# A change to a kernel

A Trainium2 kernel in raw Bass. Each change is traced through the code before it is run; then its result is given, and at the end why.

## The inputs

From the reference program:

~~~python
D_MODEL = 1024
BATCH = 1
SEQ = 512
DEPTH = 1
CTX_LEN = 256
GRID_W = 64
NORM_EPS = 1e-6
RW_HEAD = 64
RW_HEADS = D_MODEL // RW_HEAD
RW_DIM = RW_HEADS * RW_HEAD
RW_DECAY_LORA = 64
RW_AAA_LORA = 64
RW_GATE_LORA = 128
RW_GN_EPS = 64e-5
RW_COLS = 3 * RW_DIM + 2 * RW_DECAY_LORA + 2 * RW_AAA_LORA + RW_GATE_LORA
RW_SPLITS = (RW_DIM, 2 * RW_DIM, 3 * RW_DIM, 3 * RW_DIM + 2 * RW_DECAY_LORA, 3 * RW_DIM + 2 * RW_DECAY_LORA + 2 * RW_AAA_LORA)
SSM_DIM = 2 * D_MODEL
SSM_HEAD = 64
SSM_HEADS = SSM_DIM // SSM_HEAD
SSM_GROUPS = 4
SSM_HPG = SSM_HEADS // SSM_GROUPS
SSM_STATE = 128
SSM_CONV = 5
SSM_CHUNK = 128
SSM_BC = SSM_GROUPS * SSM_STATE
SSM_CONV_DIM = SSM_DIM + 2 * SSM_BC
SSM_COLS = SSM_DIM + SSM_CONV_DIM + 2 * SSM_HEADS
GATE_COLS = 2 * D_MODEL
N_IN = RW_COLS + SSM_COLS + GATE_COLS
IN_SPLITS = (RW_COLS, RW_COLS + SSM_COLS)
N_EXPERTS = 16
EXPERT_FF = 1024
EC_CAPACITY = 2
F32 = jnp.float32
RET_HEADS = 4
RET_DK = 128
GDN_HEADS = 4
GDN_DK = 128
def setup_inputs(seed=0):
    out = dict(first_inputs(seed))
    for name, value in second_inputs(seed + 1).items():
        if name != "x":
            out[name + "_2"] = value
    return out
def setup_inputs(seed=0):
    import zlib
    import numpy as np
    out = dict(_drawn_inputs(seed))
    spreads = {}
    factors = {'norm2_post': 7.26,
     'rw_w2': 2.853,
     'rw_a0': 2.948,
     'rw_ln_w': 5.894,
     'rw_ln_b': 4.918,
     'ssm_conv_b': 2.711,
     'ssm_d': 4.277,
     'ssm_norm': 3.924,
     'mod_b_2': 3.171,
     'norm_mix_w_2': 6.648,
     'gdn_a_log_2': 3.306,
     'gdn_norm_w_2': 8.0,
     'norm_ffn_w_2': 4.952,
     'b_group_2': 7.866,
     'b_router_2': 27.464}
    for name, (base, spread) in spreads.items():
        noise = np.random.default_rng([zlib.crc32(name.encode()), seed]).standard_normal(out[name].shape)
        drawn = base * np.exp(spread * noise) if base else spread * noise
        out[name] = jnp.asarray(drawn.astype(out[name].dtype))
    for name, factor in factors.items():
        out[name] = (out[name] * factor).astype(out[name].dtype)
    return out
~~~

## The kernel

This version passes the check below. Parts that the changes do not touch are left out, as marked.

~~~python
from contextlib import ExitStack, contextmanager
import numpy as np
import concourse.bass as bass
from concourse import mybir
F32 = mybir.dt.float32
U32 = mybir.dt.uint32
ALU = mybir.AluOpType
ACT = mybir.ActivationFunctionType
AX = mybir.AxisListType
P = 128
D = 1024
KC = D // P
SEQ, CTX = 512, 256
NT = CTX + SEQ
# ... lines 15 to 18 left out
RW_C = 64
RW_NCH = NT // RW_C
RW_CC = CTX // RW_C
PAIRS = D // P
NPAR = 16
NE = 16
SLOTS = 96
# ... lines 26 to 68 left out
    at, where = 0, {}
    for name, a in parts.items():
        where[name] = (at, at + a.shape[1])
# ... lines 72 to 82 left out
    where = {name: (P * n, P * n + P) for n, name in enumerate(parts)}
# ... lines 84 to 86 left out
def free_copies(ap, n):
    return ap.unsqueeze(2).broadcast_to([ap.shape[0], ap.shape[1], n])
def per_unit(ap, n):
    return ap.unsqueeze(1).broadcast_to([ap.shape[0], n, ap.shape[1]])
# ... lines 91 to 102 left out
    halves = lambda k: ((slice(CTX, NT), 0), (slice(0, CTX), 1))
# ... lines 104 to 107 left out
        bias, g = sb("op_bias", [P, 2 * KC]), sb("op_g", [P, KC])
# ... lines 109 to 113 left out
        ps = keep.enter_context(nc.psum_tensor("op_ps", [P, 8, 512], F32, allow_name_mangling=True))
# ... lines 115 to 276 left out
def rwkv(nc, cst, hT, xw, xa, xg, w, slabs, lora, pars, ya_dram, mods):
    NU = 2 * RW_NCH
    cs, mod_a, mod_b = mods
    ident, fold, halves = cst("ident"), cst("fold"), cst("halves")
    MU, W0, A0, KK, KA, RK, LNW, LNB = 0, 6, 8, 10, 11, 12, 13, 14
    MW, SLOTS = 320, 2
# ... lines 283 to 285 left out
    rows = lambda h: slice(64 * h, 64 * h + 64)
    cols = lambda x: slice(64 * x, 64 * x + 64)
    quad = lambda q: slice(4 * q, 4 * q + 4)
    eight = lambda g: slice(8 * g, 8 * g + 8)
    quarter = lambda x: slice(32 * x, 32 * x + 32)
    of_dir = lambda d: slice(RW_NCH * d, RW_NCH * d + RW_NCH)
    is_ctx = lambda q: q % 3 == 0
    chunks = lambda a: a.rearrange("p (c v) -> p c v", v=64)
    with ExitStack() as keep:
        sb = lambda name, shape: keep.enter_context(nc.sbuf_tensor(name, shape, F32))
        lws = sb("rw_lw", [P, 2, 2, P])
# ... lines 297 to 300 left out
        kc, vc, rc = sb("rw_k", [P, NT]), sb("rw_v", [P, NT]), sb("rw_r", [P, SEQ])
        kk, qq, ee, e1 = (sb(f"rw_{n}", [P, NT]) for n in ("kk", "q", "e", "e1"))
        sgs, aas = sb("rw_sg", [P, 2, NT]), sb("rw_a", [P, 2, NT])
        norm = sb("rw_norm", [P, 2, 12])
        kr = sb("rw_kr", [P, NU, P])
        bk = sb("rw_bk", [P, NU, P])
        tk = sb("rw_tk", [P, NU, 2, 256])
        kx = sb("rw_kx", [P, NU, P])
        xt = sb("rw_xt", [P, NU, 64])
        mid = sb("rw_mid", [P, NU, 32])
        diag = sb("rw_diag", [P, 32, 32])
# ... lines 312 to 315 left out
        ksum = sb("rw_ksum", [P, SEQ])
# ... lines 317 to 325 left out
        ps = keep.enter_context(nc.psum_tensor("rw_ps", [P, 8, 512], F32))
# ... lines 327 to 337 stand in the diff
        def mod_parts(c):
            for g, r0, r1, lo, hi, at in mod_stores:
                m, first = (mod_a, (c + 4) * 512 + at) if at < 512 else (mod_b, c * 768 + at - 512)
                yield mrow[32 * g + r0:32 * g + r1, lo:hi], m[1][:, first:first + hi - lo].broadcast_to([r1 - r0, hi - lo]), m[2][0:r1 - r0, first:first + hi - lo]
        with stage(nc) as (s, block, _):
            scan_done = [s.scan_done0, s.scan_done1]
            state_ready = [s.state_ready0, s.state_ready1]
# ... lines 345 to 394 left out
            def _(pool):
# ... lines 396 to 398 left out
                for c in range(PAIRS):
                    if c:
                        pool.wait_ge(s.far_done, c)
                        pool.wait_ge(s.xt_ready, 12 * c - 4)
                        pool.wait_ge(s.turned, 2 * c)
                    pool.memset(diag[:, :, NU:32], 0.0).then_inc(s.diag_padded, 1)
                    pool.memset(xb[:, :, :], 0.0).then_inc(s.xb_zero, 1)
                    pool.wait_ge(s.xb_zero, c + 1)
# ... lines 407 to 433 stand in the diff
                    n = KC * c + k
# ... lines 435 to 437 left out
                    for g in range(4):
                        mm = pe.matmul(ps[quarter(g), MOD, 0:MW], cond[:, k, :], mw[:, k % SLOTS, MW * g:MW * g + MW], start=k == 0, stop=k == KC - 1)
# ... lines 440 to 451 stand in the diff
                        for h in range(2):
                            r = rows(h)
                            mm = pe.matmul(ps[r, YT, cols(x)], t1[r, x, :], ident[r, r], start=True, stop=True)
                    mm.then_inc(s.y_turned, 1)
# ... lines 456 to 495 stand in the diff
                    pe.wait_ge(s.tokens_kept, 6 * c + 6)
# ... lines 497 to 501 left out
                def join_first(c):
                    pe.wait_ge(s.turned, 2 * c + 1)
                    pe.wait_ge(s.rhs_kept, 3 * c + 2)
                    for u in range(NU):
                        for h in range(2):
                            lo, hi = quarter(2 * h), quarter(2 * h + 1)
                            bank = 7 if u < 16 else 4
                            mm = pe.matmul(ps[hi, bank, 32 * (u % 16):32 * (u % 16) + 32], mid[lo, u, :], by_row[lo, u, :], start=True, stop=True)
                    mm.then_inc(s.mid_done, 1)
                def join_second(c):
                    pe.wait_ge(s.turned, 2 * c + 2)
                    pe.wait_ge(s.mid_kept, 4 * c + 4)
                    for u in range(NU):
                        for h in range(2):
                            lo, hi = quarter(2 * h), quarter(2 * h + 1)
                            at = slice(32 * (u % RW_NCH), 32 * (u % RW_NCH) + 32)
# ... lines 518 to 522 left out
                def wu(c, q):
                    if q >= 2:
                        pe.wait_ge(s.wu_kept, 6 * c + q - 1)
                    for x in range(4):
                        for h in range(2):
                            u = 4 * q + x
                            mm = pe.matmul(ps[rows(h), 4 + q % 2, P * x:P * x + P], xt[rows(h), u, :], kx[rows(h), u, :], start=True, stop=True)
                    mm.then_inc(s.wu_done, 1)
# ... lines 531 to 552 stand in the diff
                        if step > 1:
                            pe.wait_ge(state_ready[d], 10 * c + step - 1)
                        if step + 1 < RW_NCH:
# ... lines 556 to 567 stand in the diff
                                mm = pe.matmul(ps[rows(h), Y, cols(order[d][step] - RW_CC)], tk[rows(h), u, 1, 0:64], state(d, step)[rows(h), :],
                                               start=False, stop=end, skip_group_check=True)
                            if end:
                                mm.then_inc(s.y_done, 1)
                for c in range(-1, PAIRS):
                    core, p = c >= 0, c + 1
                    prep = p < PAIRS
                    if core:
                        pe.wait_ge(s.shifted_v, c + 1)
# ... lines 577 to 602 stand in the diff
                        keys(c, 2)
                    if prep:
                        project_part(1, 0, 6, 8)
                        pe.wait_ge(s.gates, 4 * p + 4)
# ... lines 607 to 642 left out
                    for q in range(6):
# ... lines 644 to 647 left out
                        if prep:
                            if q == 2:
# ... lines 650 to 665 stand in the diff
                        if prep and step <= 4:
                            project_part(2, 1, 2 * step - 2, 2 * step)
                turn_y(LAST)
# ... lines 669 to 680 stand in the diff
                def factors(p, d):
                    act.wait_ge(s.exponents, 2 * p + d + 1)
                    if d == 0:
                        act.wait_ge(s.kk_summed, p + 1)
                        act.activation(e1[:, :], qq[:, :], ACT.Exp, scale=-KAPPA).then_inc(s.first_exp, 1)
                    else:
                        act.activation(e1[:, :], ee[:, :], ACT.Exp, scale=KAPPA).then_inc(s.first_exp, 1)
# ... lines 688 to 702 stand in the diff
                    act.activation(st[:, 2, :], st[:, 2, :], ACT.Sqrt).then_inc(s.deviation, 1)
                def keep_wu(c, q):
                    act.wait_ge(s.wu_done, 6 * c + q + 1)
# ... lines 706 to 713 stand in the diff
                    par = pars2[:, p % 2, :]
                    if core:
# ... lines 716 to 744 stand in the diff
                            act.wait_ge(s.rhs_done, 3 * c + g + 1)
                            act.copy(kx[:, eight(g), 64:P], chunks(ps[:, 4 + g, :])).then_inc(s.rhs_kept, 1)
                        act.wait_ge(s.turned, 2 * c + 1)
                        for x in range(4):
                            act.copy(xt[quarter(x), of_dir(1), quarter(x % 2)], by_row[quarter(x), of_dir(1), :]).then_inc(s.xt_ready, 1)
# ... lines 750 to 772 left out
                    if prep:
                        act.wait_ge(s.norm_inverse, p + 1)
                        wide = norm[:, 0, :].unsqueeze(2).broadcast_to([P, 12, 64])
                        act.copy(kk[:, :].rearrange("p (t c) -> p t c", c=64), wide).then_inc(s.norm_wide, 1)
# ... lines 777 to 783 stand in the diff
                            keep_wu(c, q)
                    if prep:
                        factors(p, 1)
                        act.activation(half[:, :, :], half[:, :, :], ACT.Exp, scale=-KAPPA).then_inc(s.halved, 1)
# ... lines 788 to 791 left out
            def _(dve):
                dve.wait_ge(s.cleared, 3)
                dve.tensor_copy(cond[:, :, 0:3], cs[:, :, :]).then_inc(s.cond_set, 1)
# ... lines 795 to 812 stand in the diff
                    for j in range(31):
# ... lines 814 to 822 left out
                    dve.transpose(by_col[:, :, :].rearrange("p u i -> p i u"), xb[:, :, :]).then_inc(s.turned, 1)
                def neighbours(p, j, part, dst, u, n):
                    dve.wait_ge(s.named(f"centred{j}{part}"), p + 1)
                    par = pars2[:, p % 2, :]
# ... lines 827 to 833 stand in the diff
                    link(dve.tensor_scalar(half[:, d, :], q3[:, :, RW_C - 1], 0.5, None, ALU.mult))
                    link(dve.tensor_tensor(q3, q3, free_copies(half[:, d, :], RW_C), ALU.subtract))
# ... lines 836 to 842 stand in the diff
                    link(dve.scalar_tensor_tensor(aa, aa, 1.0, kc[:, :], ALU.add, ALU.mult))
                    if d == 0:
                        dve.tensor_copy(ksum[:, :], aa[:, CTX:NT]).then_inc(s.ksum_started, 1)
# ... lines 846 to 848 left out
                def fill(p, d):
# ... lines 850 to 856 left out
                    dve.wait_ge(s.shifted_r, p + 1)
# ... lines 858 to 864 stand in the diff
                    ins.then_inc(s.mr_kept, 1)
# ... lines 866 to 870 left out
                for c in range(-1, PAIRS):
                    core, p = c >= 0, c + 1
                    prep = p < PAIRS
                    par = pars2[:, p % 2, :]
# ... lines 875 to 878 left out
                    if core:
                        dve.wait_ge(s.bonus_done, c + 1)
# ... lines 881 to 887 stand in the diff
                    if core:
                        dve.wait_ge(s.mod_bias, NMOD * (c + 1))
                        dve.wait_ge(s.mod_used, KC * (c + 1))
# ... lines 891 to 897 stand in the diff
                        dve.wait_ge(s.norm_root, p + 1)
                        dve.reciprocal(norm[:, 0, :], norm[:, 1, :]).then_inc(s.norm_inverse, 1)
                    if core:
# ... lines 901 to 910 stand in the diff
                    if core:
                        keep_mr(c, 3)
                        dve.wait_ge(s.mr_kept, 6 * c + 4)
# ... lines 914 to 918 left out
                    if prep:
# ... lines 920 to 929 stand in the diff
# ... lines 930 to 979 left out
SSM_H, SSM_G, SSM_C = 32, 4, 128
HPG = SSM_H // SSM_G
NCH = NT // SSM_C
CCH = CTX // SSM_C
GW = HPG * 64
# ... lines 985 to 1004 left out
def ssm_branch(nc, cst, hT, hTp, dt_slab, dt_bias, a_log, tok, ssq, blocks, z_slabs, pars, dcoef, gains, yb_dram, cum_dram, w, wz, gate_slabs):
# ... lines 1006 to 1008 left out
    A, B, T, ST, YI, IN = (0, 1), 2, 3, (4, 5), 6, 7
# ... lines 1010 to 1015 left out
        par = sb("sg_par", [P, SSM_G, 36])
# ... lines 1017 to 1026 left out
        xw = sb("sg_xw", [P, 2, GW])
# ... lines 1028 to 1035 left out
        ps = keep.enter_context(nc.psum_tensor("sg_ps", [P, 8, 512], F32))
        DT, CUM, ACROSS = 4, (5, 6), (7, 4)
        wdt = zs[:, 0, :].rearrange("p (k n) -> p k n", k=KC)
        bias, alog = zs[:, 1, 0:64], zs[:, 1, 64:128]
# ... lines 1040 to 1483 left out
        ps = keep.enter_context(nc.psum_tensor("mg_ps", [P, 8, 512], F32))
# ... lines 1485 to 1551 left out
def settle(nc, cst, source, rows, norm, x_in, x_out, cols, head, lg, xT=None, xn_dram=None, xn_keep=None, x_keep=None, ahead=()):
    NTT, H, KB = SEQ // P, 2, 8
    STEPS = ((0, 0), (1, 0), (0, 1), (1, 1), (2, 0), (2, 1), (3, 0), (3, 1))
    step_of = {th: n for n, th in enumerate(STEPS)}
    m, slabs, left, right = source
# ... lines 1557 to 1572 left out
        place = lambda t: t % xn.shape[1]
        ssy, ssx, ry, rx = sb("se_ssy", [P, NTT, H]), sb("se_ssx", [P, NTT, H]), sb("se_ry", [P, NTT]), sb("se_rx", [P, NTT])
        sc, g = sb("se_sc", [P, KC]), sb("se_g", [P, KC])
        ps = keep.enter_context(nc.psum_tensor("se_ps", [P, 8, 512], F32, allow_name_mangling=True))
# ... lines 1577 to 1782 left out
CAP = 2 * SEQ // NE
EX_RING = 8
def choice_experts(nc, cst, lg, positions, idx, scat, xn_dram, a_col, sh_col, ring, spare, early, w_slabs, ye):
    PER, REG, SPARE = 12, len(ring), len(spare)
    FIRST = REG + SPARE
    NTT, PAIRS_E, ROUNDS = SEQ // P, NE // 2, CAP // 8
# ... lines 1789 to 1794 left out
        at = sb("ct_at", [NE, CAP], U32)
        best = sb("ct_best", [NE, 2, 2, CAP])
        place = sb("ct_place", [P, 2, PAIRS_E])
# ... lines 1798 to 1803 left out
        ps = keep.enter_context(nc.psum_tensor("ex_ps", [P, 8, 512], F32, allow_name_mangling=True))
# ... lines 1805 to 1952 left out
        bias = sb("gd_bias", [P, H])
        alog = sb("gd_alog", [P, H])
        x, u, v, z = (sb(n, [P, CH2, H]) for n in ("gd_x", "gd_u", "gd_v", "gd_z"))
        ps = keep.enter_context(nc.psum_tensor("gd_ps", [P, 2, 512], F32, allow_name_mangling=True))
# ... lines 1957 to 2011 left out
    at = lambda h, a, c: tok[:, a, c, h:h + 1]
# ... lines 2013 to 2018 left out
        par = sb("mh_par", [P, HEADS, 16])
# ... lines 2020 to 2029 left out
        turned = sb("mh_turned", [P, 3, SEQ])
# ... lines 2031 to 2038 left out
        nothing = sb("mh_nothing", [P, D])
        ps = keep.enter_context(nc.psum_tensor("mh_ps", [P, 8, 512], F32))
# ... lines 2041 to 2233 left out
                def gates(h, n):
                    t, dst = n % 4, (gate_r, gate_g)[n // 4 - 1]
                    i = 8 * h + n - 4
                    act.wait_ge(s.token_major, 12 * h + n + 1)
                    act.activation(dst[:, t, :], ps[:, 4 + t, 0:256], ACT.Silu)
                    if i >= 2:
                        act.wait_ge(s.gated, i - 1)
                    act.activation(sg[:, n % 2, :], ps[:, 4 + t, 256:512], ACT.Sigmoid).then_inc(s.token_kept, 1)
# ... lines 2242 to 2495 left out
        ps = keep.enter_context(nc.psum_tensor("rt_ps", [P, 2, 512], F32, allow_name_mangling=True))
        landed, rows = before
# ... lines 2498 to 2573 left out
    both = [slice(64 * b, 64 * b + 64) for b in range(2)]
    quarter = [slice(32 * n, 32 * n + 32) for n in range(4)]
# ... lines 2576 to 2578 left out
    U, UQ, T, XT, Y = (0, 1), (2, 7), 3, 4, 6
# ... lines 2580 to 2593 left out
        ps = keep.enter_context(nc.psum_tensor("ge_ps", [P, 8, 512], F32, allow_name_mangling=True))
# ... lines 2595 to 2883 left out
    halves = lambda w: f(np.stack([slab(w, 512 * n, 512 * n + 512) for n in range(w.shape[1] // 512)]))
# ... lines 2885 to 2956 left out
              xw, xa, xg = (rw.enter_context(nc.sbuf_tensor(n, [P, NT], F32)) for n in ("xw", "xa", "xg"))
# ... lines 2958 to 3008 left out
            rows = [nc.sbuf_tensor(name, shape, F32, side="right") for name, shape in (("x4", [P, 4, D]), ("gate4", [P, D]), ("gate_q", [P, 512]), ("orow4", [P, D]))]
# ... lines 3010 to 3036 left out
~~~

## The check

Each version is built for the chip and then run in the instruction-level simulator with its race detector on. The run must end, and the outputs must be finite and agree with the reference within bounds. A version can fail by a data race, a semaphore race, a deadlock, NaN or inf, wrong values, a read of memory that it has not written, or a refusal by the build. The simulator fills memory that was never written with NaN and refuses most reads of bytes that still belong to an earlier tile. The race detector takes semaphore waits and drains, with what follows from them, as order. Queue order serves between TensorE's matmuls and transposes, except in the row-tile case below; on another engine it does not order a compute instruction's write after an earlier compute instruction's read, whatever the distance. It also counts as data races, when nothing orders them, two engines on one PSUM bank and 32-partition quadrant, reads included; two matmuls from different row tiles of one tiling mode into one bank and quadrant; and two Pool instructions in which different Q7 cores both read or both write the same 16 partitions, the cores being counted from each operand's start partition. A wait on an engine's compute instruction covers its earlier compute instructions. Most reads of SBUF or PSUM bytes last written under another tensor's name are refused, padding included.

## Change 1, to the kernel above

~~~diff
--- before.py
+++ after.py
@@ -327,11 +327,18 @@
         facs = fac[:, :, :].rearrange("p d c -> p (d c)")
         state = lambda d, step: kx[:, unit(d, 0), 0:64] if step == 1 else kx[:, unit(d, step), 64:P]
         token_cut = lambda a, lo=0: a.rearrange("p (c t) -> p c t", t=RW_C)[:, lo:, :]
-        XW, XA, XC = 1, 2, 3
-        SCAN, Y, MOD, GATE, YT = (7, 0), 4, 1, 5, 4
+        XS, XC = (1, 0), 3
+        SCAN, Y, MOD, GATE, YT = (7, 2), 4, 1, 5, 4
         PRODUCTS = (0, 1, 3, 5, 6, 8, 10)
-        NEAR = (2, 1, 0)
-        product_bank = lambda q: 4 if q else NEAR[0]
+        NEAR = ((2, 3), (0, 1))
+        crossed = lambda u: u // 2 % 2
+        place = lambda h, u: rows(h ^ crossed(u))
+        by_four = lambda lo, n: [lo + i + x for i in range(0, n, 4) for x in (0, 2, 1, 3)]
+        first_product = lambda q: 4 if q else 0
+        two_banks = lambda bank: ps[:, bank:bank + 2, :].rearrange("p b (x m) -> p (b x) m", m=256)
+        twelve = lambda banks: banks[:, :, 0:384].rearrange("p b (a y n) -> p a b y n", a=3, y=2)
+        split = lambda a: a.rearrange("p (a b y) n -> p a b y n", b=2, y=2)
+        straight_y = [(j, d) for j in (0, 1, 4, 5) for d in range(2)]
         halved = lambda a: a.rearrange("p (d u) n -> p d u n", d=2)
         mod_stores = [(0, 0, 2, 0, 320, 0), (1, 0, 2, 0, 192, 320), (1, 2, 3, 192, 320, 512), (2, 2, 3, 0, 320, 640), (3, 2, 3, 0, 320, 960)]
         NMOD = 16 * len(mod_stores)
@@ -407,27 +414,30 @@
                     pool.memset(xb[:, :, :].rearrange("p i c -> p (i c)")[:, 0:1024:33], -1.0).then_inc(s.xb_set, 1)
             @block.tensor
             def _(pe):
-                where = {(1, 0): ps[:, 0, :], (1, 1): ps[:, 3, 0:256], (2, 0): ps[:, 1, :], (2, 1): ps[:, 3, 256:512], (0, 0): ps[:, 2, :]}
+                where = {(1, 0): ps[:, 2, :], (1, 1): ps[:, 3, 0:256], (2, 0): ps[:, 1, :], (2, 1): ps[:, 3, 256:512], (0, 0): ps[:, 0, :]}
                 def project_part(j, part, k0, k1):
                     for k in range(k0, k1):
                         tokens = hT[:, k, CTX:NT] if part == 0 else hT[:, k, 0:CTX]
                         mm = pe.matmul(where[j, part], w[:, k, P * j:P * j + P], tokens, start=k == 0, stop=k == KC - 1)
                     if k1 == KC:
                         mm.then_inc(s.named(f"projected{j}{part}"), 1)
-                def lora_products(p, d):
-                    for j, src in enumerate((xw, xa)):
-                        pe.matmul(ps[:, (XW, XA)[j], :], lws[rows(d), p % 2, j, :], src[rows(d), CTX:NT], start=True, stop=True)
-                        mm = pe.matmul(ps[:, XC, CTX * j:CTX * j + CTX], lws[rows(d), p % 2, j, :], src[rows(d), 0:CTX], start=True, stop=True)
-                    mm.then_inc(s.lora_done, 1)
+                def lora_products(p, j):
+                    src = (xw, xa)[j]
+                    left = [lws[rows(d), p % 2, j, :] for d in range(2)]
+                    pe.matmul(ps[:, XS[0], :], left[0], src[rows(0), CTX:NT], start=True, stop=True)
+                    pe.matmul(ps[:, XC, CTX:2 * CTX], left[1], src[rows(1), 0:CTX], start=True, stop=True).then_inc(s.lora_half, 1)
+                    pe.matmul(ps[:, XS[1], :], left[1], src[rows(1), CTX:NT], start=True, stop=True)
+                    pe.wait_ge(s.lora_half, 2 * p + j + 1)
+                    pe.matmul(ps[:, XC, 0:CTX], left[0], src[rows(0), 0:CTX], start=True, stop=True).then_inc(s.lora_done, 1)
                 def kk_sums(p):
                     pe.wait_ge(s.kk_squared, p + 1)
                     for t in range(6):
-                        mm = pe.matmul(ps[:, 0, 2 * t:2 * t + 2], e1[:, P * t:P * t + P], halves[:, 0:P:64], start=True, stop=True)
+                        mm = pe.matmul(ps[:, 2, 2 * t:2 * t + 2], e1[:, P * t:P * t + P], halves[:, 0:P:64], start=True, stop=True)
                     mm.then_inc(s.kk_summed, 1)
                 def kk_spread(p):
                     pe.wait_ge(s.norm_wide, p + 1)
                     for t in range(6):
-                        out = ps[:, 3, P * t:P * t + P] if t < 2 else ps[:, 0, P * (t - 2):P * (t - 2) + P]
+                        out = ps[:, 3, P * t:P * t + P] if t < 2 else ps[:, 2, P * (t - 2):P * (t - 2) + P]
                         mm = pe.transpose(out, kk[:, P * t:P * t + P], ident)
                     mm.then_inc(s.norm_spread, 1)
                 def modulate(c, k):
@@ -440,12 +450,14 @@
                     mm.then_inc(s.mod_used, 1)
                 def near(c, d):
                     pe.wait_ge(s.filled, 2 * c + d + 1)
+                    if c:
+                        pe.wait_ge(state_ready[1], 10 * c)
                     left, right = (kr, bk) if d else (bk, kr)
-                    for u in range(RW_NCH * d, RW_NCH * d + RW_NCH):
+                    for u in by_four(RW_NCH * d, RW_NCH):
+                        at = u % RW_NCH // 4 * 2 + u % 2
                         for h in range(2):
-                            mm = pe.matmul(ps[rows(h), NEAR[u // 8], cols(u % 8)], left[rows(h), u, 0:64], right[rows(h), u, 0:64], start=True, stop=True)
-                        if u % 8 == 7:
-                            mm.then_inc(s.near_done, 1)
+                            mm = pe.matmul(ps[place(h, u), NEAR[d][crossed(u)], cols(at)], left[rows(h), u, 0:64], right[rows(h), u, 0:64], start=True, stop=True)
+                    mm.then_inc(s.near_done, 1)
                 def turn_y(c):
                     pe.wait_ge(s.normed, c + 1)
                     for x in range(8):
@@ -456,40 +468,38 @@
                 def turn_v(c):
                     if c:
                         pe.wait_ge(state_ready[0], 10 * c)
-                    for x in range(RW_NCH):
+                    for x in by_four(0, RW_NCH):
                         for h in range(2):
-                            mm = pe.matmul(ps[rows(h), 6 + x // 8, cols(x % 8)], vc[rows(h), cols(x)], fold[rows(h), :], start=True, stop=True)
+                            mm = pe.matmul(ps[place(h, x), 6 + crossed(x), cols(x // 4 * 2 + x % 2)], vc[rows(h), cols(x)], fold[rows(h), :], start=True, stop=True)
                     mm.then_inc(s.v_turned, 1)
                 def keys(c, q):
                     n = 64 if is_ctx(q) else P
                     if q == 0:
-                        pe.wait_ge(s.near_kept, 3 * c + 1)
+                        pe.wait_ge(s.near_kept, 2 * c + 2)
                     else:
                         pe.wait_ge(s.masked, 10 * c + PRODUCTS[q])
                     if q == 1:
                         pe.wait_ge(s.readout, c)
-                    for x in range(4):
+                    for x in (0, 2, 1, 3):
+                        u, at = 4 * q + x, 256 * (x % 2)
                         for h in range(2):
-                            u = 4 * q + x
-                            mm = pe.matmul(ps[rows(h), product_bank(q), P * x:P * x + n], bk[rows(h), u, 64:P], kr[rows(h), u, 0:n], start=True, stop=True)
+                            mm = pe.matmul(ps[place(h, u), first_product(q) + x // 2, at:at + n], bk[rows(h), u, 64:P], kr[rows(h), u, 0:n], start=True, stop=True)
                     mm.then_inc(s.products, 1)
                     if not is_ctx(q):
-                        for x in range(4):
+                        for x in (0, 2, 1, 3):
+                            u, at = 4 * q + x, 256 * (x % 2) + P
                             for h in range(2):
-                                u = 4 * q + x
-                                mm = pe.matmul(ps[rows(h), 5, cols(x)], bk[rows(h), u, 0:64], kr[rows(h), u, 64:P], start=True, stop=True)
+                                mm = pe.matmul(ps[place(h, u), 4 + x // 2, at:at + 64], bk[rows(h), u, 0:64], kr[rows(h), u, 64:P], start=True, stop=True)
                         mm.then_inc(s.products, 1)
                     if q:
                         pe.wait_ge(s.tokens_kept, 6 * c + q)
                     else:
                         pe.wait_ge(s.v_kept, 2 * c + 2)
-                    for side in range(2):
-                        for x in range(4):
+                    for side, src in enumerate((bk[:, :, 0:64], bk[:, :, 64:P], kr[:, :, 0:64])):
+                        for x in (0, 2, 1, 3):
+                            u, at = 4 * q + x, 256 * (x % 2) + 64 * side
                             for h in range(2):
-                                pe.matmul(ps[rows(h), 6, cols(2 * x + side)], bk[rows(h), 4 * q + x, cols(side)], fold[rows(h), :], start=True, stop=True)
-                    for x in range(4):
-                        for h in range(2):
-                            mm = pe.matmul(ps[rows(h), 7, cols(4 * (q % 2) + x)], kr[rows(h), 4 * q + x, 0:64], fold[rows(h), :], start=True, stop=True)
+                                mm = pe.matmul(ps[place(h, u), 6 + x // 2, at:at + 64], src[rows(h), u, :], fold[rows(h), :], start=True, stop=True)
                     mm.then_inc(s.tokens, 1)
                 def value_part(c):
                     pe.wait_ge(s.masked, 10 * c + 10)
@@ -531,22 +541,31 @@
                 def mr(c, q):
                     n = 64 if is_ctx(q) else P
                     pe.wait_ge(s.wu_kept, 6 * c + q + 1)
-                    if q >= 2:
-                        pe.wait_ge(s.mr_kept, 6 * c + q - 1)
-                    for x in range(4):
-                        u = 4 * q + x
+                    if q:
+                        pe.wait_ge(s.mr_kept, 6 * c + q)
+                    for x in (0, 2, 1, 3):
+                        u, at = 4 * q + x, 256 * (x % 2)
                         for h in range(2):
-                            mm = pe.matmul(ps[rows(h), 6 + q % 2, P * x:P * x + n], tk[rows(h), u, 0, 0:64], tk[rows(h), u, 0, P:P + n], start=True, stop=True)
+                            mm = pe.matmul(ps[place(h, u), 6 + x // 2, at:at + n], tk[rows(h), u, 0, 0:64], tk[rows(h), u, 0, P:P + n], start=True, stop=True)
                     mm.then_inc(s.mr_done, 1)
-                def new_part(c):
-                    for g in range(3):
-                        if g == 2:
-                            pe.wait_ge(s.mr_kept, 6 * c + 5)
-                        for u in range(8 * g, 8 * g + 8):
+                def new_part(c, d):
+                    if d:
+                        pe.wait_ge(s.mr_kept, 6 * c + 6)
+                    for u in by_four(RW_NCH * d, RW_NCH):
+                        at = u % RW_NCH // 4 * 2 + u % 2
+                        for side in range(2):
+                            for h in range(2):
+                                mm = pe.matmul(ps[place(h, u), 4 + 2 * d + crossed(u), cols(at)], tk[rows(h), u, side, P:192], tk[rows(h), u, side, 64:P], start=side == 0, stop=side == 1)
+                    mm.then_inc(s.n_done, 1)
+                def crossed_y(c):
+                    for n, j in enumerate((2, 3, 6, 7)):
+                        for d in range(2):
+                            v = RW_NCH * d + RW_CC + j
                             for side in range(2):
                                 for h in range(2):
-                                    mm = pe.matmul(ps[rows(h), 4 + g, cols(u % 8)], tk[rows(h), u, side, P:192], tk[rows(h), u, side, 64:P], start=side == 0, stop=side == 1)
-                        mm.then_inc(s.n_done, 1)
+                                    mm = pe.matmul(ps[place(h, v), Y, cols(j)], tk[rows(h), v, side, 192:256], tk[rows(h), v, side, 64:P],
+                                                   start=n == 0 and d == 0 and side == 0, stop=False, skip_group_check=True)
+                    mm.then_inc(s.y_crossed, 1)
                 def scan_step(c, step):
                     for d in range(2):
                         u = unit(d, step)
@@ -556,12 +575,12 @@
                             for h in range(2):
                                 mm = pe.matmul(ps[rows(h), SCAN[d], 0:64], tk[rows(h), u, 0, 0:64], state(d, step)[rows(h), :], start=True, stop=True)
                             mm.then_inc(scan_done[d], 1)
-                        if step <= 8:
-                            v = RW_NCH * d + step - 1 + RW_CC
+                        if step <= 8 and d == 0:
+                            j, e = straight_y[step - 1]
+                            v = RW_NCH * e + RW_CC + j
                             for side in range(2):
                                 for h in range(2):
-                                    pe.matmul(ps[rows(h), Y, cols(step - 1)], tk[rows(h), v, side, 192:256], tk[rows(h), v, side, 64:P],
-                                              start=step == 1 and d == 0 and side == 0, stop=False, skip_group_check=True)
+                                    pe.matmul(ps[rows(h), Y, cols(j)], tk[rows(h), v, side, 192:256], tk[rows(h), v, side, 64:P], start=False, stop=False, skip_group_check=True)
                         if step >= RW_CC:
                             end = step == RW_NCH - 1 and d == 1
                             for h in range(2):
@@ -577,26 +596,30 @@
                         near(c, 0)
                         turn_v(c)
                         near(c, 1)
+                    if prep:
+                        if p:
+                            pe.wait_ge(s.w_in, 16 * p)
+                        if core:
+                            pe.wait_ge(s.near_kept, 2 * c + 1)
+                        project_part(1, 0, 0, 3)
+                    if core:
+                        pe.wait_ge(s.near_kept, 2 * c + 1)
+                        pe.wait_ge(s.prepared, c + 1)
+                        pe.matmul(ps[:, 3, :], halves, ksum[:, :], start=True, stop=True).then_inc(s.bonus_done, 1)
                         keys(c, 0)
                         if c:
                             turn_y(c - 1)
-                        pe.wait_ge(s.prepared, c + 1)
-                        pe.matmul(ps[:, 3, :], halves, ksum[:, :], start=True, stop=True).then_inc(s.bonus_done, 1)
-                    if prep:
-                        if p:
-                            pe.wait_ge(s.w_in, 16 * p)
-                        if core:
-                            pe.wait_ge(s.near_kept, 3 * c + 3)
-                        project_part(1, 0, 0, 3)
+                    if prep:
+                        project_part(1, 0, 3, 5)
+                    if core:
+                        keys(c, 1)
+                    if prep:
                         pe.wait_ge(lora_in[p % 2], 16 * (p // 2) + 16)
                         if core:
                             pe.wait_ge(s.bonus_kept, c + 1)
                             pe.wait_ge(s.masked, 10 * c + 1)
                         lora_products(p, 0)
-                    if core:
-                        keys(c, 1)
-                    if prep:
-                        project_part(1, 0, 3, 6)
+                        project_part(1, 0, 5, 6)
                         pe.wait_ge(s.gates, 4 * p + 2)
                         lora_products(p, 1)
                     if core:
@@ -650,16 +673,22 @@
                                 kk_spread(p)
                             project_part(2, 0, q, q + 1)
                     if core:
-                        new_part(c)
-                    if prep:
-                        project_part(2, 0, 6, 8)
-                    if core:
-                        pe.wait_ge(s.mr_kept, 6 * c + 6)
-                        pe.wait_ge(s.n_kept, 3 * c + 3)
+                        new_part(c, 0)
+                    if prep:
+                        project_part(2, 0, 6, 7)
+                    if core:
+                        new_part(c, 1)
+                    if prep:
+                        project_part(2, 0, 7, 8)
+                    if core:
+                        pe.wait_ge(s.n_kept, 2 * c + 2)
+                        crossed_y(c)
                         pe.wait_ge(s.own_in, 32 * c + 32)
                         pe.matmul(ps[:, GATE, :], gw[:, :], xg[:, CTX:NT], start=True, stop=True).then_inc(s.gate_done, 1)
                     if prep:
                         pe.wait_ge(s.kk_done, p + 1)
+                    if core:
+                        pe.wait_ge(s.y_crossed, c + 1)
                     for step in range(1, RW_NCH):
                         if core:
                             scan_step(c, step)
@@ -669,12 +698,13 @@
             @block.scalar
             def _(act):
                 act.wait_ge(s.cleared, 3)
-                def gates(p, d):
-                    act.wait_ge(s.lora_done, 2 * p + d + 1)
+                def gates(p, j):
+                    act.wait_ge(s.lora_done, 2 * p + j + 1)
                     par = pars2[:, p % 2, :]
-                    for j, (dst, bias) in enumerate(((sgs, W0 + d), (aas, A0 + d))):
-                        act.activation(dst[:, d, CTX:NT], ps[:, (XW, XA)[j], :], ACT.Sigmoid, bias=par[:, bias:bias + 1])
-                        act.activation(dst[:, d, 0:CTX], ps[:, XC, CTX * j:CTX * j + CTX], ACT.Sigmoid, bias=par[:, bias:bias + 1]).then_inc(s.gates, 1)
+                    for d in range(2):
+                        dst, bias = (sgs, W0 + d) if j == 0 else (aas, A0 + d)
+                        act.activation(dst[:, d, CTX:NT], ps[:, XS[d], :], ACT.Sigmoid, bias=par[:, bias:bias + 1])
+                        act.activation(dst[:, d, 0:CTX], ps[:, XC, CTX * d:CTX * d + CTX], ACT.Sigmoid, bias=par[:, bias:bias + 1]).then_inc(s.gates, 1)
                 def centre(p, j, part, dst, src):
                     act.wait_ge(s.named(f"projected{j}{part}"), p + 1)
                     act.activation(dst, src, ACT.Copy, scale=rest[:, j:j + 1]).then_inc(s.named(f"centred{j}{part}"), 1)
@@ -688,15 +718,17 @@
                     act.wait_ge(s.first_exp, 2 * p + d + 1)
                     act.activation(qq[:, :], qq[:, :], ACT.Exp, scale=KAPPA)
                     act.activation(ee[:, :], ee[:, :], ACT.Exp, scale=-KAPPA).then_inc(s.factors, 1)
-                def keep_diag(c, g):
-                    act.wait_ge(s.near_done, 3 * c + g + 1)
+                def keep_diag(c, d):
+                    act.wait_ge(s.near_done, 2 * c + d + 1)
+                    banks = ps[:, NEAR[d][0]:NEAR[d][1] + 1, :]
                     for x in range(4):
-                        blocks = ps[quarter(x), NEAR[g], :].rearrange("p (u i) -> p i u", i=64)[:, quarter(x % 2), :]
-                        act.copy(diag[quarter(x), :, eight(g)], blocks).then_inc(s.diag_kept, 1)
-                def keep_mid(c, g):
+                        blocks = twelve(banks[quarter(x)])[:, :, :, :, quarter(x % 2)].rearrange("p a b y i -> p i a b y")
+                        act.copy(diag[quarter(x), :, of_dir(d)].rearrange("p i (a b y) -> p i a b y", b=2, y=2), blocks).then_inc(s.diag_kept, 1)
+                def keep_mid(c, d):
+                    banks = ps[:, NEAR[d][0]:NEAR[d][1] + 1, :]
                     for h in range(2):
-                        far = ps[quarter(2 * h), NEAR[g], :].rearrange("p (u i) -> p u i", i=64)[:, :, 32:64]
-                        ins = act.copy(mid[quarter(2 * h), eight(g), :], far)
+                        far = twelve(banks[quarter(2 * h)])[:, :, :, :, 32:64]
+                        ins = act.copy(split(mid[quarter(2 * h), of_dir(d), :]), far)
                     ins.then_inc(s.near_kept, 1)
                 def deviation(c):
                     act.wait_ge(s.variance, c + 1)
@@ -706,8 +738,8 @@
                     act.copy(tk[:, quad(q), 0, 0:P], ps[:, 4 + q % 2, :].rearrange("p (u n) -> p u n", n=P)).then_inc(s.wu_kept, 1)
                 def keep_tokens(c, q):
                     act.wait_ge(s.tokens, 6 * c + q + 1)
-                    act.copy(tk[:, quad(q), :, P:192], ps[:, 6, :].rearrange("p (u s k) -> p u s k", s=2, k=64))
-                    act.copy(kx[:, quad(q), 0:64], ps[:, 7, 256 * (q % 2):256 * (q % 2) + 256].rearrange("p (u k) -> p u k", k=64)).then_inc(s.tokens_kept, 1)
+                    act.copy(tk[:, quad(q), :, P:192], two_banks(6)[:, :, 0:P].rearrange("p u (s k) -> p u s k", k=64))
+                    act.copy(kx[:, quad(q), 0:64], two_banks(6)[:, :, P:192]).then_inc(s.tokens_kept, 1)
                 for c in range(-1, PAIRS):
                     core, p = c >= 0, c + 1
                     prep = p < PAIRS
@@ -716,29 +748,24 @@
                         keep_diag(c, 0)
                         keep_mid(c, 0)
                         act.wait_ge(s.v_turned, c + 1)
-                        turned = chunks(ps[:, 6:8, :].rearrange("p b n -> p (b n)")[:, 0:NT])
                         for d in range(2):
-                            act.copy(tk[:, of_dir(d), 1, 64:P], turned).then_inc(s.v_kept, 1)
+                            act.copy(split(tk[:, of_dir(d), 1, 64:P]), twelve(ps[:, 6:8, :])).then_inc(s.v_kept, 1)
                         keep_diag(c, 1)
                         if c:
                             deviation(c - 1)
-                        keep_diag(c, 2)
                         keep_mid(c, 1)
-                        keep_mid(c, 2)
                         keep_tokens(c, 0)
+                        keep_tokens(c, 1)
                     if prep:
                         act.wait_ge(par_in[p % 2], 16 * (p // 2) + 16)
                         act.wait_ge(s.rest_ready, p + 1)
                         gates(p, 0)
-                    if core:
-                        keep_tokens(c, 1)
-                    if prep:
                         gates(p, 1)
                     if core:
                         for q in range(2, 6):
                             keep_tokens(c, q)
                     if prep:
-                        centre(p, 1, 0, kc[:, CTX:NT], ps[:, 0, :])
+                        centre(p, 1, 0, kc[:, CTX:NT], ps[:, 2, :])
                         centre(p, 1, 1, kc[:, 0:CTX], ps[:, 3, 0:256])
                     if core:
                         for g in range(3):
@@ -777,7 +804,7 @@
                     if core:
                         keep_wu(c, 2)
                     if prep:
-                        centre(p, 0, 0, rc[:, :], ps[:, 2, :])
+                        centre(p, 0, 0, rc[:, :], ps[:, 0, :])
                         factors(p, 0)
                     if core:
                         for q in range(3, 6):
@@ -795,18 +822,17 @@
                 link = linker(dve, s.dve_link)
                 def mask(c, q):
                     keep_mask = cst("keep_f" if q < 3 else "keep_b").rearrange("p (a n) -> p a n", n=64)
-                    got = ps[:, product_bank(q), :].rearrange("p (u a n) -> p u a n", u=4, a=2)
+                    got = two_banks(first_product(q))[:, :, 0:P].rearrange("p u (a n) -> p u a n", a=2)
                     out = tk[:, quad(q), 1, :].rearrange("p u (a n) -> p u a n", n=64)
-                    dve.wait_ge(s.products, 10 * c + PRODUCTS[q] + 1)
+                    dve.wait_ge(s.products, 10 * c + PRODUCTS[q] + (1 if is_ctx(q) else 2))
                     if is_ctx(q):
                         dve.tensor_tensor(out[:, :, 0, :], got[:, :, 0, :], per_unit(keep_mask[:, 0, :], 4), ALU.mult).then_inc(s.masked, 1)
                     else:
                         both = keep_mask.unsqueeze(1).broadcast_to([P, 4, 2, 64])
                         dve.tensor_tensor(out[:, :, 0:4:3, :], got, both, ALU.mult).then_inc(s.masked, 1)
-                        dve.wait_ge(s.products, 10 * c + PRODUCTS[q] + 2)
-                        dve.tensor_tensor(tk[:, quad(q), 0, 192:256], chunks(ps[:, 5, 0:256]), per_unit(keep_mask[:, 1, :], 4), ALU.mult).then_inc(s.masked, 1)
+                        dve.tensor_tensor(tk[:, quad(q), 0, 192:256], two_banks(4)[:, :, P:192], per_unit(keep_mask[:, 1, :], 4), ALU.mult).then_inc(s.masked, 1)
                 def substitute(c):
-                    dve.wait_ge(s.diag_kept, 12 * c + 12)
+                    dve.wait_ge(s.diag_kept, 8 * c + 8)
                     dve.wait_ge(s.diag_padded, c + 1)
                     dve.wait_ge(s.xb_set, c + 1)
                     link(dve.transpose(low[:, :, :], diag[:, :, :]))
@@ -827,7 +853,7 @@
                     link(dve.scalar_tensor_tensor(dst[:, 1:n], u[:, 0:n - 1], par[:, 2 * j:2 * j + 1], dst[:, 1:n], ALU.mult, ALU.add))
                     link(dve.scalar_tensor_tensor(dst[:, 0:n - 1], u[:, 1:n], par[:, 2 * j + 1:2 * j + 2], dst[:, 0:n - 1], ALU.mult, ALU.add))
                 def exponents(p, d):
-                    dve.wait_ge(s.gates, 4 * p + 2 * d + 1)
+                    dve.wait_ge(s.gates, 4 * p + d + 1)
                     sg = sgs[:, d, :]
                     link(dve.tensor_tensor_scan(qq[:, :], cst("chunk_start"), sg, 0.0, ALU.mult, ALU.add))
                     q3 = qq[:, :].rearrange("p (c t) -> p c t", t=RW_C)
@@ -836,7 +862,7 @@
                     dve.tensor_tensor(ee[:, :], qq[:, :], sg, ALU.subtract).then_inc(s.exponents, 1)
                 def write_keys(p, d):
                     dve.wait_ge(s.exponents, 2 * p + d + 1)
-                    dve.wait_ge(s.gates, 4 * p + 2 * d + 2)
+                    dve.wait_ge(s.gates, 4 * p + d + 3)
                     sg, aa, ka = sgs[:, d, :], aas[:, d, :], pars2[:, p % 2, KA:KA + 1]
                     link(dve.tensor_tensor(sg, kk[:, :], aa, ALU.mult))
                     link(dve.tensor_scalar(aa, aa, -1.0, ka, ALU.add, ALU.mult))
@@ -858,7 +884,7 @@
                     dve.tensor_tensor(kr[:, ul, 64:P], token_cut(rc[:, :]), token_cut(rf[:, :], RW_CC), ALU.mult).then_inc(s.filled, 1)
                 def keep_mr(c, q):
                     dve.wait_ge(s.mr_done, 6 * c + q + 1)
-                    got = ps[:, 6 + q % 2, :].rearrange("p (u a n) -> p u a n", u=4, a=2)
+                    got = two_banks(6)[:, :, 0:P].rearrange("p u (a n) -> p u a n", a=2)
                     ins = dve.tensor_tensor(tk[:, quad(q), 0, 0:64], got[:, :, 0, :], per_unit(fold, 4), ALU.add)
                     if not is_ctx(q):
                         ins = dve.tensor_tensor(tk[:, quad(q), 1, 0:64], got[:, :, 1, :], kr[:, quad(q), 64:P], ALU.add)
@@ -881,7 +907,7 @@
                         dve.tensor_tensor(t2, chunks(ps[:, 3, :]), chunks(vc[:, CTX:NT]), ALU.mult).then_inc(s.bonus_kept, 1)
                         substitute(c)
                     if prep:
-                        neighbours(p, 1, 0, kc[:, CTX:NT], ps[:, 0, :], SEQ)
+                        neighbours(p, 1, 0, kc[:, CTX:NT], ps[:, 2, :], SEQ)
                         neighbours(p, 1, 1, kc[:, 0:CTX], ps[:, 3, 0:256], CTX)
                         dve.sem_inc(s.shifted_k, 1)
                         exponents(p, 0)
@@ -891,7 +917,7 @@
                         dve.tensor_tensor(mrow[:, :], ps[:, MOD, 0:MW], mrow[:, :], ALU.add).then_inc(s.mod_done, 1)
                     if prep:
                         dve.wait_ge(s.kk_summed, p + 1)
-                        dve.tensor_scalar(norm[:, 0, :], ps[:, 0, 0:12], 1e-12, None, ALU.max).then_inc(s.norm_floor, 1)
+                        dve.tensor_scalar(norm[:, 0, :], ps[:, 2, 0:12], 1e-12, None, ALU.max).then_inc(s.norm_floor, 1)
                     if core:
                         keep_mr(c, 0)
                     if prep:
@@ -901,10 +927,10 @@
                         keep_mr(c, 1)
                         keep_mr(c, 2)
                     if prep:
-                        neighbours(p, 0, 0, rc[:, :], ps[:, 2, :], SEQ)
+                        neighbours(p, 0, 0, rc[:, :], ps[:, 0, :], SEQ)
                         dve.sem_inc(s.shifted_r, 1)
                         dve.wait_ge(s.norm_spread, p + 1)
-                        dve.scalar_tensor_tensor(kk[:, CTX:NT], kc[:, CTX:NT], par[:, KK:KK + 1], ps[:, 0, :], ALU.mult, ALU.mult)
+                        dve.scalar_tensor_tensor(kk[:, CTX:NT], kc[:, CTX:NT], par[:, KK:KK + 1], ps[:, 2, :], ALU.mult, ALU.mult)
                         dve.scalar_tensor_tensor(kk[:, 0:CTX], kc[:, 0:CTX], par[:, KK:KK + 1], ps[:, 3, 0:256], ALU.mult, ALU.mult).then_inc(s.kk_done, 1)
                         dve.wait_ge(s.kk_done, p + 1)
                         write_keys(p, 0)
@@ -920,10 +946,11 @@
                         exponents(p, 1)
                     if core:
                         keep_mr(c, 5)
-                        for g in range(3):
-                            dve.wait_ge(s.n_done, 3 * c + g + 1)
-                            dve.tensor_tensor(kx[:, eight(g), 0:64], chunks(ps[:, 4 + g, :]), free_copies(facs[:, eight(g)], 64), ALU.mult).then_inc(s.n_kept, 1)
-                        dve.wait_ge(s.n_kept, 3 * c + 3)
+                        for d in range(2):
+                            dve.wait_ge(s.n_done, 2 * c + d + 1)
+                            scale = split(free_copies(facs[:, of_dir(d)], 64))
+                            dve.tensor_tensor(split(kx[:, of_dir(d), 0:64]), twelve(ps[:, 4 + 2 * d:6 + 2 * d, :]), scale, ALU.mult).then_inc(s.n_kept, 1)
+                        dve.wait_ge(s.n_kept, 2 * c + 2)
                         scan_step(c, 1)
                         scan_step(c, 2)
                     if prep:
~~~

### Trace

1. The hunks, in order.
 - Constants: XS=(1,0), SCAN=(7,2), NEAR=((2,3),(0,1)), the `place`/`crossed` head swap, and the views `two_banks`, `twelve`, `split`.
 - PE `where`, kk_sums, kk_spread: k moves to bank 2, r to bank 0.
 - `lora_products`: now per j, new semaphore `lora_half`.
 - `near`, `turn_v`, `keys`: crossed banks 3, 1, 5, 7; near_done and near_kept become 2 per pair.
 - `mr`: banks 6 and 7 for each q. `new_part`: per direction, banks 4-7. `crossed_y`: new, bank 4, semaphore `y_crossed`. `scan_step`: straight Y only.
 - PE order: bonus before keys(c,0), keys(c,1) before lora.
 - ACT: gates per j, keep_diag, keep_mid, keep_tokens, v_kept.
 - DVE: mask, substitute, gate counts, keep_mr, n_kept.

2. Do unit indices and PSUM columns agree? In `twelve`, u=4a+2b+y lies in bank b at column block 2a+y. The writer uses `u % RW_NCH // 4 * 2 + u % 2` and crossed(u)=u//2%2. u=0 gives bank 0, block 0. u=7 gives bank 1, block 3. u=11 gives bank 1, block 5. u=12 has crossed 0 and u=14 crossed 1, so direction 1 matches. `two_banks` gives u=2b+x, column 256x, and the writers use x//2 and 256*(x%2). These agree.

3. Are heads still paired after the swap? For a crossed unit, near, keys and turn_v put head h at rows(1-h). xt, the masked block, the tokens, the values and kx are then all swapped, and `wu` works within rows. `mr` reads rows(h) and writes place(h,u), which restores the head before `fold` and `kr[:, quad(q), 64:P]`, both straight, are added. `new_part` also restores it before multiplication by facs. `crossed_y` covers j=2,3,6,7: v=6,7,10,11 and 18,19,22,23, all crossed. `straight_y` covers v=4,5,8,9,16,17,20,21, all uncrossed. The eight entries run at steps 1 to 8 under d==0. The data flow is consistent.

4. Row tiles in one call: in a crossed bank row tile 0 writes partitions 64-127 and row tile 1 writes 0-63; a straight bank has the reverse. Apart from `lora_products` (bank 3, step 7), no call gives both row tiles one bank and quadrant. That leaves the changes of role over time.

5. Bank 4: new_part(c,0) writes it straight, and DVE reads it before n_kept. PE waits `s.n_kept, 2 * c + 2` before crossed_y. Straight writes follow `pe.wait_ge(s.y_crossed, c + 1)`, on the last crossed matmul, which covers its earlier ones. The start flag is only on the first matmul of each head, so it clears both halves once. The first term into each straight column then finds clear bits and overwrites, and later terms add.

6. Bank 5: keys are crossed. value_part follows masked 10c+10, so DVE has read all products. wu is straight; new_part(c,0) writes crossed after mr(c,5) waited wu_kept 6c+6. Bank 7: the last mr is read before mr_kept 6c+6, which new_part(c,1) awaits, and SCAN[0] follows n_kept 2c+2. turn_v of the next pair waits state_ready[0]=10c. Ordered.

7. Lora, j=0: row tile 0 writes bank 1, row tile 1 writes bank 3 upper and bank 0. Then lora_half 2p+1 is awaited before row tile 0 enters bank 3. For j=1, gates>=4p+2 means ACT has read both directions of j=0. Banks 0 and 1 last held keys(c,0), read before masked 10c+1; bank 3 held the bonus, read before bonus_kept. The Trainium skill's PSUM page says different row tiles in one bank need software ordering, which these waits supply.

8. Bank 2: scan d=1 of pair c-1 ends at state_ready[1]=10c, awaited in near. project(1,0) waits near_kept 2c+1, which follows the ACT diag and mid reads. kk_sums follows kk_squared. kk_spread follows norm_wide, after the norm was read. Scan follows kk_done. In the last pair, with no prep, the near read is closed by near_kept. Bank 0: r is projected in left-out lines after gates 4p+4. Bank 3: bonus now waits near_kept 2c+1. Bank 1 near data is closed by near_kept 2c+2, and keys(c,0) data by masked 10c+1.

9. Counts. near_done, 1 per d: keep_diag waits 2c+d+1. diag_kept 4 per d: substitute waits 8c+8. gates: j=0 gives 4p+1 and 4p+2, j=1 gives 4p+3 and 4p+4; exponents waits 4p+d+1 and write_keys 4p+d+3. masked is 1,2,2,1,2,2=10, and PRODUCTS agrees. mask waits for the second product of banks 4 and 5 before any read, so PE does not write during DVE's read.

10. Can the tighter `mr` wait deadlock? mr(c,1) needs keep_mr(c,0), after kk_summed and mod_used. mr(c,2) needs keep 1, after norm_root, and wu_kept 6c+3 already required norm_inverse. mr(c,4) needs keep 3, which needs norm_spread, issued at q==2. mr(c,3) needs only keep 2. No cycle appears in the printed order. keys(c,1) before lora needs masked, readout and tokens_kept(0); ACT now keeps tokens 1 before gates, matching. Placement of readout and mask(c,0) is left out.

11. Does mr(c,0) entering bank 7 early meet a join? The read by join_first's consumer precedes mid_kept, which join_second awaits. wu_kept 6c+1 comes from ACT after the xt writes as printed. join_second's bank lines are left out.

12. Operand shapes. v_kept and n_kept read PSUM steps 128, 512, 64, 1, where the last two merge to give three free dims; the SBUF side merges to two. keep_diag reads i=1, a=128, b=512, y=64: four free dims that cannot merge, and keep_mid likewise. The SBUF page speaks of a 4-D tensor layout; the vector page names three 3-D patterns only for tensor_tensor, and n_kept fits that if equal-step dims merge. For ACTIVATE the Trainium skill does not state a smaller count. This stays an open risk of a build refusal.

13. Weighing: bank roles, head swaps and counts close on printed waits. The riskiest new access is the straight Y matmul into bank 4 after `crossed_y`, closed by `pe.wait_ge(s.y_crossed, c + 1)`. The residual doubt is the four-dim ACT source of keep_diag. A pass is forecast, with build refusal next.

Verdict before the run: it passes the check (chance of passing: 66 in 100).

### Result

The version passed the check. It also gave the right result on a Trainium2 chip.

## Why change 1 passed

A near version failed with a data race:

~~~text
PsumBankConflict: PSUM bank conflict (core 0): DVE READ(rw_ps) and the earlier PE WRITE(rw_ps) both use PSUM bank 4, partitions 0-31, and nothing orders them: the earlier instruction is PE instruction #327 and engine DVE is only synchronized with PE instructions through #322.
Prior Instruction I-1212 :  PE Matmult out=[dt.float32@rw_ps_set+2432:[[4096, 64], [1, 64]]] in=[dt.float32@rw_kr_set+704:[[3072, 64], [1, 64]], dt.float32@rw_bk_set+640:[[3072, 64], [1, 64]]] start_tensor_calc=True stop_tensor_calc=True tile_size=(64, 64) tile_position=(0, 0) 
[cut]
~~~

From that version to this one (the hunks that bear on the fault; 10 others are left out):

~~~diff
--- before.py
+++ after.py
@@ -542,8 +542,8 @@
                     n = 64 if is_ctx(q) else P
                     pe.wait_ge(s.wu_kept, 6 * c + q + 1)
-                    if q >= 2:
-                        pe.wait_ge(s.mr_kept, 6 * c + q - 1)
+                    if q:
+                        pe.wait_ge(s.mr_kept, 6 * c + q)
                     for x in (0, 2, 1, 3):
-                        u, at = 4 * q + x, 256 * (x % 2) + P * (q % 2)
+                        u, at = 4 * q + x, 256 * (x % 2)
                         for h in range(2):
                             mm = pe.matmul(ps[place(h, u), 6 + x // 2, at:at + n], tk[rows(h), u, 0, 0:64], tk[rows(h), u, 0, P:P + n], start=True, stop=True)
@@ -825,5 +825,5 @@
                     got = two_banks(first_product(q))[:, :, 0:P].rearrange("p u (a n) -> p u a n", a=2)
                     out = tk[:, quad(q), 1, :].rearrange("p u (a n) -> p u a n", n=64)
-                    dve.wait_ge(s.products, 10 * c + PRODUCTS[q] + 1)
+                    dve.wait_ge(s.products, 10 * c + PRODUCTS[q] + (1 if is_ctx(q) else 2))
                     if is_ctx(q):
                         dve.tensor_tensor(out[:, :, 0, :], got[:, :, 0, :], per_unit(keep_mask[:, 0, :], 4), ALU.mult).then_inc(s.masked, 1)
@@ -831,5 +831,4 @@
                         both = keep_mask.unsqueeze(1).broadcast_to([P, 4, 2, 64])
                         dve.tensor_tensor(out[:, :, 0:4:3, :], got, both, ALU.mult).then_inc(s.masked, 1)
-                        dve.wait_ge(s.products, 10 * c + PRODUCTS[q] + 2)
                         dve.tensor_tensor(tk[:, quad(q), 0, 192:256], two_banks(4)[:, :, P:192], per_unit(keep_mask[:, 1, :], 4), ALU.mult).then_inc(s.masked, 1)
                 def substitute(c):
~~~

The layout put both product groups of a non-context `keys(c, q)` into banks 4 and 5. The first group uses columns from `256 * (x % 2)`, the second `256 * (x % 2) + P`. DVE must therefore not read the first group while PE writes the second. `dve.wait_ge(s.products, 10 * c + PRODUCTS[q] + (1 if is_ctx(q) else 2))` ensures this.

The near version waited for `+ 1`, did the first masked multiply, and only then waited for `+ 2`. Its message fits exactly. Offset 2432 is 4·512 + 384: bank 4, column 384, so x = 1 in the second group. `rw_kr` 704 is 5·128 + 64 and `rw_bk` 640 is 5·128, so u = 5 and q = 1. PE #327 is beyond the #322 that DVE knew of. The DVE read is likely the first multiply of `mask`; the message does not print it. The rule, from the check and the PSUM page alike, goes by bank and quadrant, so disjoint columns do not help. The original kept the groups apart, in `product_bank(q)` and bank 5.

`mr` carries the same danger in banks 6 and 7. Here `pe.wait_ge(s.mr_kept, 6 * c + q)` makes each call follow the previous read. The near version waited one call less; that race was not run separately.

The trace in hindsight. Step 9 decided it: it found that `mask` waits for the second product before any read. Steps 4 to 8 closed the row-tile changes on printed waits.

Step 10 is false in "mr(c,3) needs only keep 2". It also waits `wu_kept` 6c+4, which ACT gives after `centre(p, 0, 0, ...)` and `factors(p, 0)`. The result shows no cycle there.

Step 10 treated the stricter `mr` wait only as a deadlock risk and did not say that it also closes the bank 6 and 7 conflict. Step 11 rested on left-out join lines, as did step 8 for bank 0's projection. The pass settles step 12's doubt: the ACT copies with four free dims build.

To carry over. When a change packs two matmul groups into different columns of one PSUM bank, check that the reader waits for the last group writing that bank and that the next writer waits for the last read, not just for its own columns.
